# A change to a kernel

A Trainium2 kernel in raw Bass. Each change is traced through the code before it is run; then its result is given, and at the end why.

## The inputs

From the reference program:

~~~python
D_MODEL = 1024
BATCH = 1
SEQ = 512
DEPTH = 1
HEAD_DIM = 64
ATTN_WIDTH = D_MODEL // 2
N_ATTN_HEADS = ATTN_WIDTH // HEAD_DIM
N_KV_HEADS = 2
KV_WIDTH = N_KV_HEADS * HEAD_DIM
WINDOW = 128
BLOCK = 128
ROPE_THETA = 500000.0
ROTARY_DIM = HEAD_DIM // 4
POOL_WINDOWS = (2, 4, 8, 16)
N_POOL_GROUPS = len(POOL_WINDOWS)
POOL_WIDTH = D_MODEL // 2
POOL_GROUP_WIDTH = POOL_WIDTH // N_POOL_GROUPS
MIX_WIDTH = ATTN_WIDTH + POOL_WIDTH
IN_WIDTH = ATTN_WIDTH + 2 * KV_WIDTH + POOL_WIDTH
D_FF = 2816
EPS = 1e-6
DEPTH_2 = 2
CHUNK = 64
ROPE_THETA_2 = 10000.0
A_Q_HEADS = (D_MODEL // 2) // HEAD_DIM
A_KV_HEADS = A_Q_HEADS // 4
A_WINDOW = 128
A_PREV_CHUNKS = A_WINDOW // CHUNK
B_KEY_DIM = 128
B_VAL_DIM = 128
B_HEADS = (D_MODEL // 2) // B_VAL_DIM
B_BLOCK = 32
C_HEADS = D_MODEL // HEAD_DIM
C_PREV_CHUNKS = 8
REL_CLIP = 128
CONV_WIDTH = 3
A_Q_DIM = A_Q_HEADS * HEAD_DIM
A_KV_DIM = A_KV_HEADS * HEAD_DIM
B_QK_DIM = B_HEADS * B_KEY_DIM
B_V_DIM = B_HEADS * B_VAL_DIM
def setup_inputs(seed=0):
    out = dict(first_inputs(seed))
    for name, value in second_inputs(seed + 1).items():
        if name != "x":
            out[name + "_2"] = value
    return out
def setup_inputs(seed=0):
    import zlib
    import numpy as np
    out = dict(_drawn_inputs(seed))
    spreads = {}
    factors = {'sink_logits': 64.0, 'even_sinks_2': 64.0, 'hgrn_norm_w_2': 7.749, 'ffn_conv_b_2': 3.335}
    for name, (base, spread) in spreads.items():
        noise = np.random.default_rng([zlib.crc32(name.encode()), seed]).standard_normal(out[name].shape)
        drawn = base * np.exp(spread * noise) if base else spread * noise
        out[name] = jnp.asarray(drawn.astype(out[name].dtype))
    for name, factor in factors.items():
        out[name] = (out[name] * factor).astype(out[name].dtype)
    return out
~~~

## The kernel

This version passes the check below. Parts that the changes do not touch are left out, as marked.

~~~python
import concourse.bass as bass
import numpy as np
from concourse import mybir
from contextlib import ExitStack
F32 = mybir.dt.float32
F32R = mybir.dt.float32r
U32 = mybir.dt.uint32
U16 = mybir.dt.uint16
ALU = mybir.AluOpType
ACT = mybir.ActivationFunctionType
P = 128
T = 512
D = 1024
KD = D // P
F = 2816
KF = F // P
# ... lines 17 to 25 left out
PAIR = 2 * KD * P
# ... lines 27 to 31 left out
SEVEN = ("up1", "up2")
PLAIN = 6
QUAD = KD // 2 * P
XQ = KD // 2 * HALF
TAIL = 516
_VECS = [
    ("ffn1_norm", KD), ("mix_norm", KD), ("ffn2_norm", KD), ("final_norm", KD), ("norm_w_2", 8 * KD),
    ("ffn_conv_w_2", 2 * 3 * KF), ("ffn_conv_b_2", 2 * KF), ("pool_scale", 4), ("hgrn_norm_w_2", 4),
# ... lines 40 to 57 left out
STAGES = [
    Stage("up1", "in", KF, KF, "silu"), Stage("down1", "down", 2 * KD, KD, "add"),
    Stage("in1", "in", 5, 10, "weave"), Stage("out1", "in", KD // 2, 2 * KD, "weave_add", first=4),
    Stage("up2", "in", KF, KF, "silu"), Stage("down2", "down", 2 * KD, KD, "add"),
    Stage("in2", "in", 11, 22, "weave"), Stage("out2", "in", KD // 2, 2 * KD, "weave_hold", first=4),
    Stage("up3", "in", KF, KF, "conv"), Stage("down3", "down", 2 * KD, KD, "hold"),
    Stage("in3", "in", 12, 16, "stream", lead=64), Stage("out3", "in", KD // 2, 2 * KD, "split", first=4),
    Stage("up4", "in", KF, KF, "conv"), Stage("down4", "down", 2 * KD, KD, "hold"),
# ... lines 66 to 69 left out
    _s.q0, _s.g0, _s.p0 = _q, _g, _p
# ... lines 71 to 107 left out
def wait(eng, sem, count):
    if not isinstance(count, int) or count > 0:
        eng.wait_ge(sem, count)
# ... lines 111 to 116 left out
def repeat(eng, n, body, first=0, last=0):
# ... lines 118 to 129 left out
def build(nc, x_t, vecs, weights, mixer_consts, pool_tab, small_consts, pool_w, sinks, rel_bias, out_t, scratch, skew, stop=None):
# ... lines 131 to 133 left out
    with ExitStack() as ctx:
        base = nc.sbuf_base
        place = [(base + 31) // 32 * 32]
        ROOM = T * 4
# ... lines 138 to 146 left out
        act = new("act", 2 * KF * T, F32R)
# ... lines 148 to 150 left out
        raw = new("raw", 2 * PAIR)
        w_hi = new("w_hi", 2 * PAIR, F32R)
        w_lo = new("w_lo", 2 * PAIR, F32R)
# ... lines 154 to 182 left out
        act32 = at("act32", [P, KF * T], F32, act_at)
        w_sum = at("w_sum", [P, 3 * QUAD], F32, act_at + 22 * ROOM)
# ... lines 185 to 188 left out
        open_hi = at("open_hi", [P, PAIR], F32R, act_at + 8 * ROOM)
        open_lo = at("open_lo", [P, PAIR], F32R, act_at + 12 * ROOM)
# ... lines 191 to 221 left out
        raw_landed = [sem(f"raw_landed{k}") for k in range(2)]
# ... lines 223 to 336 left out
        w_summed = sem("w_summed")
        w_sum_hi_ready, w_sum_lo_ready = sem("w_sum_hi_ready"), sem("w_sum_lo_ready")
# ... lines 339 to 348 left out
        def pool_gpsimd(eng):
            for g, w in enumerate(POOL_WINDOWS):
# ... lines 351 to 354 left out
                wait(eng, pool_diff, g)
# ... lines 356 to 443 left out
        def pair_load_act(eng, step):
# ... lines 445 to 449 left out
            eng.dma_start(raw[:, q % 2 * PAIR:(q % 2 + 1) * PAIR], weights[st.name][q - st.q0]).then_inc(raw_landed[q % 2], 16)
# ... lines 451 to 474 left out
        def slot_dve(eng, i, link, between=lambda: None):
# ... lines 476 to 676 left out
        def rope_sp(sp, a, j):
# ... lines 678 to 681 left out
            wait(sp, g_rope_read, r)
# ... lines 683 to 907 left out
        def wait_act(eng, sem, count):
# ... lines 909 to 911 left out
            wait(eng, sem, count)
        def piece_of(q, p):
            n = PAIR_TILES[q] * P // 4
            return slice(q % 2 * PAIR + p * n, q % 2 * PAIR + (p + 1) * n)
# ... lines 916 to 928 left out
        def k_piece(t, q, p):
            own = t[:, q % 2 * PAIR:(q % 2 + 1) * PAIR].rearrange("p (a k) -> p a k", a=2)
            return own[:, :, p * PAIR // 8:(p + 1) * PAIR // 8]
        def open_piece(t, p):
            return t[:, :].rearrange("p (a k) -> p a k", a=2)[:, :, p * PAIR // 8:(p + 1) * PAIR // 8]
# ... lines 934 to 942 left out
        def last_part(t, q, part):
            n = LAST_TILES[1] * P // 2
            return t[:, q % 2 * PAIR + part * n:q % 2 * PAIR + (part + 1) * n]
        def tile_half(t, q, j):
            return t[:, q % 2 * PAIR + j * KD * P:q % 2 * PAIR + (j + 1) * KD * P]
        FREED = (31, 22, 23, 24, 25, 28, 26, 29, 27, 30)
        def act_hi(name, f):
            return FREED[f] if name in ("down1", "down2") and f < len(FREED) else KF + f if name in ("down1", "down2") else f
        def act_lo(name, f):
            return (16 + f) % KF if name in ("down1", "down2") else KF + f
        def own_act(f):
            return chunk(act32, (16 + f) % KF)
# ... lines 955 to 958 left out
        def quad(t, n, count=1):
            return t[:, n * QUAD:(n + count) * QUAD]
# ... lines 961 to 964 left out
        def seven_index(st, f):
            return SEVEN.index(st.name) * (KF - PLAIN) + f - PLAIN
# ... lines 967 to 969 left out
        def first_piece(t, j):
            w = KD * P // X_LOADS
            return t[:, 0:PAIR].rearrange("p (a k) -> p a k", a=2)[:, :, j * w:(j + 1) * w]
        @block.sync
        def _(sp):
            for st in stages:
                src = weights[st.name]
                def load(i, s, st=st, src=src):
                    per = 2 if st.kind == "in" else 4
                    slot = (st.q0 + s) % 2
                    wait(sp, lo_rounded, st.q0 + s - 1 + per * i)
                    if st.kind == "in":
                        n = PAIR
# ... lines 983 to 989 left out
                    if st.q0 == 0 and s == 0 and isinstance(i, int) and i == 0:
                        w = KD * T // X_LOADS
                        for j in range(X_LOADS):
                            done = raw_landed[0] if j == X_LOADS - 1 else first_landed[j]
                            sp.dma_start(first_piece(raw, j), first_piece(a, j)).then_inc(done, 16)
# ... lines 995 to 1000 left out
                    sp.dma_start(raw[:, slot * PAIR:slot * PAIR + n], a).then_inc(raw_landed[slot], 16)
# ... lines 1002 to 1048 left out
        def _(pe):
# ... lines 1050 to 1065 left out
            def product(b, hi, lo, rhs_hi, rhs_lo, start, stop, more=False):
                own = bank(b) if isinstance(b, int) else b
                pe.matmul(own, hi, rhs_hi, start=start, stop=False, skip_group_check=more)
                pe.matmul(own, hi, rhs_lo, start=False, stop=False, skip_group_check=more)
                return pe.matmul(own, lo, rhs_hi, start=False, stop=stop, skip_group_check=more)
# ... lines 1071 to 1098 left out
            def last_tile_pe(st):
                n, q = DOWNS.index(st.name), st.q0 + 2 * KD - 2
                b = 2 * ((st.g0 + KD - 1) % 2)
                for hf in range(2):
                    for f in range(KF):
# ... lines 1104 to 1112 left out
                        last = product(bank(b + hf)[:, cols(hf)], tile_of(w_hi, slot, t), tile_of(w_lo, slot, t),
                                       half_chunk(act, act_hi(st.name, f), hf), half_chunk(act, act_lo(st.name, f), hf),
                                       f == 0, f == KF - 1)
                        if hf == 1 and f == LAST_TILES[0] - 1:
                            last.then_inc(pair_done, 1)
                        if f == KF - 1:
# ... lines 1119 to 1207 left out
            def value_product(st, pair, kk, n):
                q, k, first = st.q0 + pair, 4 * (pair % 2) + kk, 2 * ((st.g0 + 1) % 2)
                b = ((6, 7, 2 - first, 3 - first), (first, first + 1, 5, 6))[pair // 2][n]
                at_ = q % 2 * PAIR + kk * T
# ... lines 1212 to 1269 left out
            def tile_of(w, slot, t):
                return w[:, slot * PAIR + t * P:slot * PAIR + (t + 1) * P]
# ... lines 1272 to 1308 left out
            def seven_pe(st, f):
                n, q = seven_index(st, f), st.q0 + f
# ... lines 1311 to 1317 left out
                def quarter(own, blocks, c, start):
                    for k in range(KD // 2):
                        x_hi = xq[:, c * XQ + k * HALF:c * XQ + (k + 1) * HALF]
                        x_lo = xq[:, (7 + c) * XQ + k * HALF:(7 + c) * XQ + (k + 1) * HALF]
                        last = product(own, *blocks[k], x_hi, x_lo, start and k == 0, k == KD // 2 - 1, more=not start)
# ... lines 1323 to 1325 left out
                if f == PLAIN:
                    pe.wait_ge(xq_ready, SEVEN.index(st.name) + 1)
# ... lines 1328 to 1330 left out
                pe.wait_ge(w_sum_lo_ready, 3 * n + 1)
# ... lines 1332 to 1334 left out
                pe.wait_ge(w_sum_lo_ready, 3 * n + 2)
                quarter(ra, of_sum(1), 5, False).then_inc(seven_done, 1)
                pe.wait_ge(seven_kept, 3 * n + 3)
                pe.wait_ge(w_sum_lo_ready, 3 * n + 3)
# ... lines 1339 to 1399 left out
            for st in stages:
# ... lines 1401 to 1410 left out
                elif st.kind == "in":
# ... lines 1412 to 1416 left out
                    def body(i, u=2, st=st, r_hi=r_hi, r_lo=r_lo, ready=ready, mixed=mixed, stats_at=stats_at, halves=halves):
                        for s in range(u):
# ... lines 1419 to 1427 left out
                            if not begins and not second and not follows:
                                wait(pe, lo_rounded, st.q0 + s + 1 + 2 * i)
                            if not (isinstance(i, int) and i < 2 and s == 0 and not mixed):
                                wait(pe, evacuated, st.g0 + s - 1 + 2 * i)
                            elif i:
                                pe.wait_ge(evacuated, st.g0)
                            for k in range(KD):
# ... lines 1435 to 1450 left out
                                if s == 0:
                                    wait(pe, ready[0], ready[1] + k + 1)
# ... lines 1453 to 1462 left out
                    if st.name in SEVEN:
                        for i in range(PLAIN // 2):
                            body(i)
                        for f in range(PLAIN, KF):
# ... lines 1467 to 1471 left out
                else:
                    a0 = KF * ("down1", "down2", "down3", "down4").index(st.name)
                    late = st.name in ("down1", "down2")
                    def body(i, st=st, a0=a0, late=late):
                        for mm in range(2):
# ... lines 1477 to 1480 left out
                            wait(pe, evacuated, st.g0 + mm - 1 + 2 * i)
                            f = 0
                            for half in range(2):
                                s = 2 * mm + half
                                slot = (st.q0 + s) % 2
                                wait(pe, lo_rounded, st.q0 + s + 1 + 4 * i)
                                if mm == 0 and not late:
                                    wait(pe, act_ready, a0 + sum(HALF_TILES[:half + 1]))
                                for t in range(HALF_TILES[half]):
                                    if late and mm == 0 and isinstance(i, int) and i == 0:
                                        pe.wait_ge(act_ready, a0 + f + 1)
                                    last = product(b, tile_of(w_hi, slot, t), tile_of(w_lo, slot, t),
                                                   chunk(act, act_hi(st.name, f)), chunk(act, act_lo(st.name, f)), f == 0, f == KF - 1)
# ... lines 1494 to 1496 left out
        def round_weights(eng, q, i, per):
            slot = q % 2
            wait(eng, raw_landed[slot], 16 * (q // 2 + 1) + 8 * per * i)
            wait(eng, pair_done, q - 1 + per * i)
            n = PAIR_TILES[q] * P
            w = slice(slot * PAIR, slot * PAIR + n)
            eng.activation(w_hi[:, w], raw[:, w], ACT.Copy).then_inc(hi_rounded, 1)
        def round_piece(eng, piece):
            if piece:
                q, p = piece
                if p == 0:
                    eng.wait_ge(raw_landed[q % 2], 16 * (q // 2 + 1))
                    eng.wait_ge(pair_done, q - 1)
                w = piece_of(q, p)
                eng.activation(w_hi[:, w], raw[:, w], ACT.Copy).then_inc(hi_piece, 1)
        def rest_piece(eng, piece):
            if piece:
# ... lines 1514 to 1516 left out
                ins = eng.tensor_tensor(w_lo[:, w], raw[:, w], w_hi[:, w].bitcast(F32), ALU.subtract)
                if p == 3:
                    ins.then_inc(lo_rounded, 1)
        def rest_weights(eng, q, i, per):
            slot = q % 2
            wait(eng, hi_rounded, whole_rounds(q) + per * i)
            n = PAIR_TILES[q] * P
            w = slice(slot * PAIR, slot * PAIR + n)
            eng.tensor_tensor(w_lo[:, w], raw[:, w], w_hi[:, w].bitcast(F32), ALU.subtract).then_inc(lo_rounded, 1)
# ... lines 1526 to 1528 left out
        def add_square(eng, r, m, parity):
            wait(eng, sq_ready, KD * r + m + 1)
            wait(eng, ssum_ready, KD * r + m)
# ... lines 1532 to 1543 left out
        def rest_x(eng, n, m, col):
            wait(eng, x_hi_ready, KD * n + m + 1)
# ... lines 1546 to 1548 left out
        def _(eng):
            def root(r):
                wait(eng, ms_ready, r + 1)
# ... lines 1552 to 1580 left out
            def break_out_act(st, bar):
                q = st.q0 + st.pairs
                for m in range(KD):
                    if m < 3:
                        round_piece(eng, (q - 1, m + 1))
                    elif m < 7:
                        if m == 3:
                            eng.wait_ge(raw_landed[q % 2], 16 * (q // 2 + 1))
                        eng.activation(open_piece(open_hi, m - 3), k_piece(raw, q, m - 3), ACT.Copy)\
# ... lines 1590 to 1597 left out
            def next_weights_piece(st, q, p):
                if p == 0:
                    eng.wait_ge(raw_landed[(q + 1) % 2], 16 * ((q + 1) // 2 + 1))
                    eng.wait_ge(pair_done, q)
                eng.activation(next_piece(w_hi, st, q + 1, p), next_piece(raw, st, q + 1, p), ACT.Copy)\
# ... lines 1603 to 1649 left out
            def break_act(st, bar):
                q = st.q0 + st.pairs
                eng.wait_ge(raw_landed[(q - 1) % 2], 16 * ((q - 1) // 2 + 1))
                eng.wait_ge(pair_done, q - 2)
                for part in range(2):
                    eng.activation(last_part(w_hi, q - 1, part), last_part(raw, q - 1, part), ACT.Copy)\
# ... lines 1656 to 1659 left out
                if not ends:
                    eng.wait_ge(raw_landed[q % 2], 16 * (q // 2 + 1))
                    eng.activation(tile_half(w_hi, q, 1), tile_half(raw, q, 1), ACT.Copy).then_inc(tile1_hi, 1)
# ... lines 1663 to 1672 left out
                eng.activation(tile_half(w_hi, q, 0), tile_half(raw, q, 0), ACT.Copy).then_inc(hi_rounded, 1)
                (value_chunks_act if st.name == "down3" else chunks_act)(st, bar, q)
            def silu(f, f0):
                eng.wait_ge(gate_ready, f0 + 1 + f)
                wait(eng, prod_ready, f0 + f)
                eng.activation(gated[:, :], gate[:, :], ACT.Silu).then_inc(gated_ready, 1)
            def round_pair_summed(st, f):
                n, q = seven_index(st, f), st.q0 + f
                eng.wait_ge(w_summed, 4 * n + 2)
                eng.wait_ge(pair_done, q - 1)
                w = slice(q % 2 * PAIR, (q % 2 + 1) * PAIR)
                eng.activation(w_hi[:, w], raw[:, w], ACT.Copy).then_inc(hi_rounded, 1)
            def round_sum(st, f, c):
                n = seven_index(st, f)
                eng.wait_ge(w_summed, 4 * n + (3, 4, 4)[c])
                if n:
                    eng.wait_ge(seven_done, 6 * (n - 1) + (3, 5, 6)[c])
                eng.activation(quad(w_sum_hi, c), quad(w_sum, c), ACT.Copy).then_inc(w_sum_hi_ready, 1)
# ... lines 1691 to 1693 left out
            def round_act(st, f, f0):
                a, name = SEVEN.index(st.name), ("down1", "down2")[SEVEN.index(st.name)]
                last = (KF - PLAIN) * (a + 1) - 1
                if f < 4:
                    eng.wait_ge(w_sum_lo_ready, 3 * (last + 1))
                elif f < 10:
                    eng.wait_ge(seven_done, 6 * last + (3, 5, 6)[(f - 4) // 2])
                else:
                    eng.wait_ge(pair_done, st.q0 + KF)
                eng.wait_ge(prod_ready, f0 + f + 1)
                eng.activation(chunk(act, act_hi(name, f)), own_act(f), ACT.Copy).then_inc(prod_hi, 1)
            def seven_act(st, f, f0):
                nxt, a = f + 1, SEVEN.index(st.name)
                if f < PLAIN:
                    if 0 < f < PLAIN - 2:
                        round_weights(eng, st.q0 + f + 2, 0, 0)
                    if f == PLAIN - 2:
                        round_pair_summed(st, PLAIN)
                        for c in range(3):
                            round_sum(st, PLAIN, c)
# ... lines 1714 to 1720 left out
                n = seven_index(st, f)
                ra, rb, _ = seven_banks(st, f)
                more = nxt < KF
                wait(eng, fourth_ready, n)
                keep(prod[:, 0:HALF], ra, 6 * n + 1)
                if more:
                    round_pair_summed(st, nxt)
                else:
                    round_weights(eng, st.q0 + KF, 0, 0)
# ... lines 1730 to 1733 left out
                if more:
                    round_sum(st, nxt, 0)
# ... lines 1736 to 1738 left out
                if more:
                    round_sum(st, nxt, 1)
                    round_sum(st, nxt, 2)
# ... lines 1742 to 1745 left out
                if not more:
                    round_weights(eng, st.q0 + KF + 1, 0, 0)
                    for j in range(8, KF):
# ... lines 1749 to 1753 left out
            for j in range(X_LOADS):
                last = j == X_LOADS - 1
                eng.wait_ge(raw_landed[0] if last else first_landed[j], 16)
                eng.activation(first_piece(w_hi, j), first_piece(raw, j), ACT.Copy).then_inc(hi_rounded if last else first_hi, 1)
# ... lines 1758 to 1760 left out
            eng.wait_ge(raw_landed[1], 16)
            for p in range(4):
                eng.activation(k_piece(w_hi, 1, p), k_piece(raw, 1, p), ACT.Copy).then_inc(hi_rounded if p == 3 else second_hi, 1)
            for m in range(KD):
                square_apart(eng, 0, m)
            for st in stages:
# ... lines 1767 to 1836 left out
                f0 = KF * ("up1", "up2", "up3", "up4").index(st.name) if st.name.startswith("up") else 0
# ... lines 1838 to 1851 left out
                def pair_step(i, s, per, st=st, f0=f0):
                    f = s + 2 * i
                    if st.evac in ("silu", "conv"):
                        next_weights(i, s, per)
                        wait(eng, gate_ready, f0 + 1 + f)
# ... lines 1857 to 1875 left out
                if st.name in SEVEN:
                    for f in range(KF):
# ... lines 1878 to 1897 left out
        def _(eng):
# ... lines 1899 to 1903 left out
            def inverse(r):
                wait(eng, std_ready, r + 1)
                eng.reciprocal(inv4, std4).then_inc(inv_ready, 1)
                wait(eng, spread, r + 1)
# ... lines 1908 to 1988 left out
            def opening_rest(st, q, p):
# ... lines 1990 to 1993 left out
                ins = eng.tensor_tensor(open_piece(open_lo, p), k_piece(raw, q, p), open_piece(open_hi, p).bitcast(F32), ALU.subtract)
# ... lines 1995 to 2025 left out
            def next_rest(st, q, p):
# ... lines 2027 to 2030 left out
                eng.tensor_tensor(next_piece(w_lo, st, q + 1, p), next_piece(raw, st, q + 1, p),
                                  next_piece(w_hi, st, q + 1, p).bitcast(F32), ALU.subtract)\
                    .then_inc(lo_rounded if p == 3 else next_lo, 1)
            def value_chunks_dve(st, bar, q):
                order = tiles_in_order(st)
                for i in range(len(order) + 2):
# ... lines 2037 to 2042 left out
                    if i == 1:
                        eng.wait_ge(hi_rounded, whole_rounds(q))
                        eng.tensor_tensor(tile_half(w_lo, q, 0), tile_half(raw, q, 0), tile_half(w_hi, q, 0).bitcast(F32),
                                          ALU.subtract).then_inc(lo_rounded, 1)
                    if i == 4:
                        evacuate_half(st, 1)
                    if 2 <= i < 6:
                        hf, m = order[i - 2]
                        rest_x_half(st, bar, m, hf)
                    if i == 5:
                        inverse_half(st, 1)
                    if i in (11, 13, 15, 17):
                        next_rest(st, q, (i - 11) // 2)
            def second_half_dve(st, bar, q):
                for m in range(1, KD + 2):
                    if m < KD:
                        scale_half(st, bar, m, 1)
                    if m >= 2:
                        rest_x_half(st, bar, m - 2, 1)
                half = KD * T // 2
                for p in range(4):
                    next_rest(st, q, p)
                    if p == 1:
                        eng.wait_ge(sq_ready, KD * (bar["stat"] + 1))
                    if p in (1, 2):
                        link(eng.tensor_tensor(squares[:, 0:half], squares[:, 0:half], squares[:, half:2 * half], ALU.add))
                        half //= 2
                eng.tensor_tensor(ssum[:, :], squares[:, 0:T], squares[:, T:2 * T], ALU.add).then_inc(ssum_ready, KD)
            def break_dve(st, bar):
                q, n = st.q0 + st.pairs, DOWNS.index(st.name)
                eng.wait_ge(last_hi, n + 1)
                eng.tensor_tensor(last_part(w_lo, q - 1, 0), last_part(raw, q - 1, 0), last_part(w_hi, q - 1, 0).bitcast(F32),
                                  ALU.subtract).then_inc(last_lo, 1)
                eng.wait_ge(pair_done, q - 2)
                own = bank(2 * ((st.g0 + KD - 2) % 2))
                if st.evac == "add":
                    to = chunk(h, KD - 2)
                    eng.scalar_tensor_tensor(to, own, st.factor, to, ALU.mult, ALU.add).then_inc(evacuated, 1)
                else:
                    eng.tensor_copy(chunk(y, KD - 2), own).then_inc(evacuated, 1)
                eng.wait_ge(hi_rounded, whole_rounds(q - 1))
                eng.tensor_tensor(last_part(w_lo, q - 1, 1), last_part(raw, q - 1, 1), last_part(w_hi, q - 1, 1).bitcast(F32),
                                  ALU.subtract).then_inc(lo_rounded, 1)
                add_square(eng, st.stat, KD - 2, 0)
                ends = bar["x_index"] is None
                if not ends:
                    eng.wait_ge(tile1_hi, n + 1)
                    link(eng.tensor_tensor(tile_half(w_lo, q, 1), tile_half(raw, q, 1), tile_half(w_hi, q, 1).bitcast(F32), ALU.subtract))
                evacuate_half(st, 0)
                inverse_half(st, 0)
                if ends:
                    for m in range(KD):
                        if m == KD - 2:
                            evacuate_half(st, 1)
                        scale_half(st, bar, m, 0)
                    inverse_half(st, 1)
                    for m in range(KD):
                        scale_half(st, bar, m, 1)
                    return
                if st.name == "down3":
                    value_chunks_dve(st, bar, q)
                    return
                for m in range(KD + 2):
                    if m < KD:
                        scale_half(st, bar, m, 0)
                    if m == 1:
                        eng.wait_ge(hi_rounded, whole_rounds(q))
                        eng.tensor_tensor(tile_half(w_lo, q, 0), tile_half(raw, q, 0), tile_half(w_hi, q, 0).bitcast(F32),
                                          ALU.subtract).then_inc(lo_rounded, 1)
                    if m == 4:
                        evacuate_half(st, 1)
                    if m == KD - 1:
                        inverse_half(st, 1)
                    if m == KD + 1:
                        scale_half(st, bar, 0, 1)
# ... lines 2118 to 2136 stand in the diff
                    .then_inc(w_sum_lo_ready, 1)
            def rest_act(st, f, f0):
                name = ("down1", "down2")[SEVEN.index(st.name)]
                eng.wait_ge(prod_hi, f0 + f + 1)
                eng.tensor_tensor(chunk(act, act_lo(name, f)), own_act(f), chunk(act, act_hi(name, f)).bitcast(F32), ALU.subtract)\
                    .then_inc(act_ready, 1)
            def gated_product(st, f, f0):
                eng.wait_ge(gated_ready, f0 + f + 1)
                if f < PLAIN:
                    eng.wait_ge(evacuated, st.g0 + f + 1)
                    eng.tensor_tensor(own_act(f), gated[:, :], up[:, :], ALU.mult).then_inc(prod_ready, 1)
                    return
                ra, _, _ = seven_banks(st, f)
                eng.wait_ge(pair_done, st.q0 + f + 1)
                eng.scalar_tensor_tensor(own_act(f)[:, 0:HALF], ra, -1.0, gated[:, 0:HALF], ALU.mult, ALU.mult).then_inc(evacuated, 1)
                eng.wait_ge(fourth_ready, seven_index(st, f) + 1)
                eng.scalar_tensor_tensor(own_act(f)[:, HALF:T], up[:, HALF:T], -1.0, gated[:, HALF:T], ALU.mult, ALU.mult)\
                    .then_inc(prod_ready, 1)
            def scaled_quarters(st):
                for k in range(KD):
                    own = chunk(h, k).rearrange("p (a t) -> p a t", a=2)
                    by = rstd[:, :].rearrange("p (a t) -> p a t", a=2)
                    c, j = 2 * (k // 4), k % 4
                    to = xq32[:, xq_lo_at(c, 2)].rearrange("p (a k t) -> p a k t", a=2, k=KD // 2)[:, :, j, :]
                    ins = eng.scalar_tensor_tensor(to, own, column(vec, COL[("ffn1_norm", "ffn2_norm")[SEVEN.index(st.name)]] + k), by,
                                                   ALU.mult, ALU.mult)
                link(ins)
            def sum_quarters(st):
                x11, x21, x12, x22, s2, s1, s4 = (xq32[:, xq_lo_at(c)] for c in range(7))
                link(eng.tensor_tensor(s1, x22, x21, ALU.subtract))
                link(eng.scalar_tensor_tensor(s2, s1, -1.0, x11, ALU.mult, ALU.subtract))
                eng.tensor_tensor(x21, x11, x21, ALU.subtract)
                eng.scalar_tensor_tensor(s4, x12, -1.0, s2, ALU.mult, ALU.subtract).then_inc(xq_sum, 1)
            def rest_quarters(st):
                a = SEVEN.index(st.name)
                for j, c in enumerate((0, 2, 4, 6)):
                    count = min(2, 7 - c)
                    eng.wait_ge(xq_hi_ready, 4 * a + j + 1)
                    ins = eng.tensor_tensor(xq[:, xq_lo_at(c, count)], xq32[:, xq_lo_at(c, count)],
                                            xq[:, xq_hi_at(c, count)].bitcast(F32), ALU.subtract)
                ins.then_inc(xq_ready, 1)
            def seven_dve(st, f, f0):
                if f < PLAIN:
                    b = 5 if f == 0 else 2 * ((st.g0 + f) % 2)
                    eng.wait_ge(pair_done, st.q0 + f + 1)
                    eng.tensor_tensor(gate[:, :], bank(b), rstd[:, :], ALU.mult).then_inc(gate_ready, 1)
                    wait(eng, prod_ready, f0 + f)
                    eng.tensor_tensor(up[:, :], bank(b + 1), rstd[:, :], ALU.mult).then_inc(evacuated, 1)
# ... lines 2185 to 2191 stand in the diff
                    gated_product(st, f, f0)
                    if f == 1:
                        scaled_quarters(st)
                        sum_quarters(st)
                    if f == 3:
                        rest_quarters(st)
                    return
                n, nxt = seven_index(st, f), f + 1
                ra, rb, rc = seven_banks(st, f)
# ... lines 2201 to 2211 stand in the diff
                else:
                    for j in range(3):
                        rest_act(st, j, f0)
                eng.wait_ge(seven_kept, 3 * n + 3)
                eng.wait_ge(seven_done, 6 * n + 5)
                wait(eng, prod_ready, f0 + f)
                eng.tensor_tensor(up[:, HALF:T], ra, prod[:, HALF:T], ALU.add).then_inc(fourth_ready, 1)
                if more:
                    rest_sum(st, nxt, 1)
                else:
                    for j in range(3, 6):
                        rest_act(st, j, f0)
                eng.wait_ge(seven_done, 6 * n + 6)
                eng.tensor_tensor(gate[:, HALF:T], rb, up[:, 0:HALF], ALU.add).then_inc(gate_ready, 1)
                if more:
                    rest_sum(st, nxt, 2)
            def seven_last_dve(st, f0):
                gated_product(st, KF - 1, f0)
                for j in range(6, 8):
                    rest_act(st, j, f0)
                rest_weights(eng, st.q0 + KF + 1, 0, 0)
                for j in range(8, KF):
                    rest_act(st, j, f0)
            eng.memset(sq[:, 0:2 * P], 0.0).then_inc(warm_clear, 1)
            eng.memset(lbs[:, :], EPS)
            link(eng.memset(shifted[:, 0:2], 0.0))
            for j in range(X_LOADS):
                last = j == X_LOADS - 1
                if last:
                    eng.wait_ge(hi_rounded, 1)
                else:
                    eng.wait_ge(first_hi, j + 1)
                eng.tensor_tensor(first_piece(w_lo, j), first_piece(raw, j), first_piece(w_hi, j).bitcast(F32), ALU.subtract)\
                    .then_inc(lo_rounded if last else first_lo, 1)
                for m in range(j * KD // X_LOADS, (j + 1) * KD // X_LOADS):
                    rest_x(eng, 0, m, COL["ffn1_norm"])
            for p in range(4):
                if p < 3:
                    eng.wait_ge(second_hi, p + 1)
                else:
                    eng.wait_ge(hi_rounded, whole_rounds(1))
                eng.tensor_tensor(k_piece(w_lo, 1, p), k_piece(raw, 1, p), k_piece(w_hi, 1, p).bitcast(F32), ALU.subtract)\
                    .then_inc(lo_rounded if p == 3 else second_lo, 1)
            sum_squares(eng, 0, link)
            for st in stages:
                if st.name in IN:
                    a = IN.index(st.name)
                    end = KD * st.groups
                    if a:
                        hgrn_begin_dve(eng, link)
                    for g in range(1, end + 1):
                        if a and g == 26:
                            eng.wait_ge(std_ready, st.stat + 1)
                            eng.reciprocal(inv4, std4).then_inc(inv_ready, 1)
                        if g == (8, 31)[a]:
                            if a == 0:
                                eng.wait_ge(std_ready, st.stat + 1)
                                eng.reciprocal(inv4, std4).then_inc(inv_ready, 1)
                                eng.wait_ge(sink_landed, 16)
                                link(eng.tensor_scalar(neg_sink, sink_col, -1.0, None, ALU.mult))
                                eng.memset(gate[:, :], 1.0)
                                eng.wait_ge(pair_done, st.q0)
                                link(eng.memset(csum[:, 0:PAD + 1], 0.0))
                            eng.wait_ge(spread, st.stat + 1)
                            eng.tensor_copy(rstd[:, :], bank(STATS_BANK)).then_inc(rstd_ready, 1)
                            eng.wait_ge(rstd_ready, (2, 4)[a])
                        if a and g == 34:
                            hgrn_clear_dve(eng, link)
                        if g % KD == 0 and (a == 0 or g >= 4 * KD):
                            for j in (0, 1, 2, 3) if a and g == 4 * KD else (g // KD - 1,):
                                wait_tile(eng, st, j)
                                b = {2: TURN_BANK, 3: TURN_BANK + 1, 4: 3}.get(j if a else 0, 2 * ((st.g0 + j) % 2))
                                eng.tensor_tensor(tile_at(a, j), bank(b), rstd[:, :], ALU.mult).then_inc(evacuated, 1)
                                if a == 0 and j in (0, 1, 3):
                                    eng.wait_ge(evacuated, st.g0 + j + 1)
# ... lines 2287 to 2381 left out
                f0 = KF * ("up1", "up2", "up3", "up4").index(st.name) if st.name.startswith("up") else 0
                conv0 = KF * (st.name == "up4")
# ... lines 2384 to 2398 left out
                def pair_step(i, s, per, st=st, f0=f0, conv0=conv0, layer=layer):
                    f = s + 2 * i
                    b = 2 * ((st.g0 + s) % 2) if st.kind == "in" else 2 * ((st.g0 + s // 2) % 2)
                    if isinstance(i, int) and i == 0 and s == 0 and st.evac in ("silu", "conv"):
                        b = 5
                    done = st.q0 + s + 1 + per * i
                    if st.evac in ("silu", "conv"):
                        wait(eng, pair_done, done)
                        if st.evac == "silu":
                            eng.tensor_tensor(gate[:, :], bank(b), rstd[:, :], ALU.mult).then_inc(gate_ready, 1)
                            eng.tensor_tensor(up[:, :], bank(b + 1), rstd[:, :], ALU.mult).then_inc(evacuated, 1)
                        else:
                            eng.tensor_tensor(shifted[:, 2:], bank(b), rstd[:, :], ALU.mult).then_inc(u_ready, 1)
                            eng.tensor_tensor(up[:, :], bank(b + 1), rstd[:, :], ALU.mult).then_inc(evacuated, 1)
                            cw = COL["ffn_conv_w_2"] + layer * 3 * KF
                            tap = [column(vec, cw + j * KF + f) for j in range(3)]
                            cb = column(vec, COL["ffn_conv_b_2"] + layer * KF + f)
                            wait(eng, u_ready, conv0 + 1 + f)
                            eng.tensor_scalar(prod[:, :], shifted[:, 2:], tap[2], cb, ALU.mult, ALU.add)\
                                .then_inc(conv_a, 1)
                            wait(eng, conv_a, conv0 + 1 + f)
                            eng.scalar_tensor_tensor(gate[:, :], shifted[:, 1:T + 1], tap[1], prod[:, :], ALU.mult, ALU.add)\
                                .then_inc(conv_b, 1)
                            wait(eng, conv_b, conv0 + 1 + f)
                            eng.scalar_tensor_tensor(gate[:, :], shifted[:, 0:T], tap[0], gate[:, :], ALU.mult, ALU.add)\
                                .then_inc(gate_ready, 1)
                        next_weights(i, s, per)
                        wait(eng, gated_ready, f0 + 1 + f)
                        wait(eng, evacuated, st.g0 + s + 1 + 2 * i)
                        eng.tensor_tensor(prod[:, :], gated[:, :], up[:, :], ALU.mult).then_inc(prod_ready, 1)
                    elif st.evac == "project":
                        wait(eng, pair_done, done)
                        out = chunk(proj, f, 2 * T).rearrange("p (a t) -> p a t", a=2)
                        both = bank(b, 2).rearrange("p (a t) -> p a t", a=2)
                        eng.tensor_tensor(out, both, rstd[:, None, :].to_broadcast([P, 2, T]), ALU.mult)\
                            .then_inc(evacuated, 1)
                    elif st.kind == "in" or s % 2:
                        wait_act(eng, pair_done, done)
                        ms = [2 * s + 4 * i, 2 * s + 1 + 4 * i] if st.kind == "in" else [s // 2 + 2 * i]
                        for k, m in enumerate(ms):
                            if st.evac == "add":
                                ins = eng.scalar_tensor_tensor(chunk(h, m), bank(b + k), st.factor, chunk(h, m), ALU.mult, ALU.add)
                            else:
                                ins = eng.tensor_copy(chunk(y, m), bank(b + k))
                        ins.then_inc(evacuated, 1)
                        for k, m in enumerate(ms):
                            if st.x_index is not None:
                                rest_x(eng, st.x_index, m, st.next_norm)
                            add_square(eng, st.stat, m, k if st.kind == "in" else s // 2)
                    if st.evac not in ("silu", "conv"):
                        next_weights(i, s, per)
                    if st.evac in ("silu", "conv"):
                        wait(eng, prod_hi, f0 + 1 + f)
                        eng.tensor_tensor(chunk(act, KF + f), prod[:, :], chunk(act, f).bitcast(F32), ALU.subtract)\
                            .then_inc(act_ready, 1)
                if st.name in SEVEN:
                    for f in range(KF):
                        seven_dve(st, f, f0)
                    seven_last_dve(st, f0)
                elif st.woven:
                    pass
                elif st.kind == "in":
                    def body(i, u=2, st=st):
                        for s in range(u):
                            pair_step(i, s, 2)
                    repeat(eng, st.pairs // 2, body, first=int(st.evac != "hold"), last=1)
                    if st.pairs % 2:
                        body(st.pairs // 2, u=1)
                else:
                    def body(i, st=st):
                        for s in range(4):
                            if isinstance(i, int) and i == KD // 2 - 1 and s and st.name in DOWNS:
                                continue
                            pair_step(i, s, 4)
                    repeat(eng, KD // 2, body, last=1)
                if st.name in DOWNS:
# ... lines 2475 to 2480 stand in the diff
            eng.dma_start(tiny[0:16, 240:242], rel_bias[:, 0:2]).then_inc(table_landed, 16)
            eng.wait_ge(table_landed, 32)
            eng.tensor_copy(shifted[0:16, 2:2 + 3 * P], tiny[0:16, 240:241].to_broadcast([16, 3 * P])).then_inc(far_ready, 1)
            eng.wait_ge(far_ready, 1)
            eng.dma_start(scratch[:, 0:3 * P], shifted[0:16, 2:2 + 3 * P]).then_inc(table_landed, 16)
            eng.wait_ge(table_landed, 48)
# ... lines 2487 to 2492 stand in the diff
                    stream_gpsimd(eng)
                if st.name in IN:
                    eng.wait_ge(pair_done, st.q0)
                    a = IN.index(st.name)
                    eng.dma_start(mconst[:, :], mixer_consts[a]).then_inc(const_landed, 16)
                    if a == 0:
                        eng.memset(swapped[:, :], 0.0).then_inc(swap_clear, 1)
                        eng.dma_start(ptab[:, :], pool_tab).then_inc(tab_landed, 16)
                        eng.dma_start(pw[:, :], pool_w).then_inc(tab_landed, 16)
                if st.name == "in1":
                    pool_gpsimd(eng)
                if st.name in HALVED and BARRIERS[st.name]["kind"] == "post":
                    bar, n = BARRIERS[st.name], HALVED.index(st.name)
                    tail = bar["x_index"] is None
                    for hf, m in tiles_in_order(st):
                        if tail and (m % 2 if hf else m % 3 == 2):
                            continue
                        if hf:
                            eng.wait_ge(scaled_ready, bar["h0"] - 8 + m + 1)
                        else:
                            eng.wait_ge(a_scaled, KD * (n - 1) + m + 1)
                        own = half_chunk(h, m, hf)
                        done = tail_pool if tail else h_ready if hf else a_h
                        eng.tensor_tensor(own, own, (tail_product(m, hf) if tail else (gate, gated)[m % 2])[:, cols(hf)], ALU.add)\
                            .then_inc(done, 1)
            if stop is not None:
                eng.wait_ge(evacuated, stages[-1].g0 + stages[-1].groups)
                if stages[-1].name in BARRIERS:
                    eng.wait_ge(h_ready, BARRIERS[stages[-1].name]["h0"] + KD)
                eng.dma_start(out_t, h[:, :]).then_inc(out_landed, 16)
                eng.wait_ge(out_landed, 16)
def lay_out(inputs):
    a = {k: np.asarray(v) for k, v in inputs.items()}
    feat = lambda v: v.reshape(-1, P).T
    x_t = a["x"][0].T.reshape(KD, P, T).transpose(1, 0, 2).reshape(P, KD * T)
    vecs = np.concatenate([feat(a[n].reshape(-1)) for n, _ in _VECS], axis=1)
    def tiles(w):
        k, m = w.shape
        return w.reshape(k // P, P, m // P, P).transpose(2, 1, 0, 3).reshape(m // P, P, k)
    def pairs(t):
        return t.reshape(-1, 2, P, t.shape[-1]).transpose(0, 2, 1, 3).reshape(-1, P, 2 * t.shape[-1])
    def split(t, first, order):
        t = t.reshape(-1, P, KD, P)[:, :, order].reshape(-1, P, D)
        both = [t[:, :, :first * P], t[:, :, first * P:]]
        cols = [b.transpose(1, 0, 2).reshape(P, -1) for b in both]
        return np.concatenate(cols, axis=1).reshape(P, -1, PAIR).transpose(1, 0, 2)
    def twin(g, u):
        return pairs(np.stack([tiles(g), tiles(u)], axis=1).reshape(2 * KF, P, D))
    w = {}
    w["up1"] = twin(a["ffn1_w_gate"][0], a["ffn1_w_up"][0])
    w["down1"] = tiles(a["ffn1_w_down"][0])
    w["in1"] = pairs(tiles(a["w_in"][0])[IN1_ORDER])
    w["out1"] = split(tiles(a["w_out"][0]), BY["out1"].first, [4, 5, 6, 7, 0, 1, 2, 3])
    w["up2"] = twin(a["ffn2_w_gate"][0], a["ffn2_w_up"][0])
    w["down2"] = tiles(a["ffn2_w_down"][0])
    w["in2"] = pairs(tiles(a["even_w_in_2"][0])[IN2_ORDER])
    w["out2"] = split(tiles(a["even_w_out_2"][0]), BY["out2"].first, [4, 5, 6, 7, 0, 1, 2, 3])
    w["up3"] = twin(a["ffn_w_up_2"][0][:, :F], a["ffn_w_up_2"][0][:, F:])
    w["down3"] = tiles(a["ffn_w_down_2"][0])
    values = a["odd_w_in_2"][0][:, 2 * D:].reshape(2, 4, P, 2, T).transpose(3, 0, 2, 1, 4).reshape(4, P, PAIR)
    w["in3"] = np.concatenate([values, pairs(tiles(a["odd_w_in_2"][0][:, :2 * D])[IN3_ORDER])])
    w["out3"] = split(tiles(a["odd_w_out_2"][0]), BY["out3"].first, [0, 1, 2, 3, 4, 5, 6, 7])
    w["up4"] = twin(a["ffn_w_up_2"][1][:, :F], a["ffn_w_up_2"][1][:, F:])
    w["down4"] = tiles(a["ffn_w_down_2"][1])
    arrays = {"x_t": x_t, "vecs": vecs, **{f"w_{n}": v for n, v in w.items()}}
    arrays["pool_w"] = a["pool_w"][0].transpose(1, 0, 2).reshape(P, 4 * P)
    arrays["sinks"] = np.concatenate([a["sink_logits"][0], a["even_sinks_2"][0]]).reshape(1, 16)
    arrays["rel_bias"] = a["odd_rel_bias_2"][0][:, ::-1]
    return arrays
def shape_constants():
    t = np.arange(T, dtype=np.float32)
    p = np.arange(P)
    eye = np.eye(P, dtype=np.float32)
    def rotary(theta, dim, head=64):
# ... lines 2567 to 2613 left out
~~~

## The check

Each version is built for the chip and then run in the instruction-level simulator with its race detector on. The run must end, and the outputs must be finite and agree with the reference within bounds. A version can fail by a data race, a semaphore race, a deadlock, NaN or inf, wrong values, a read of memory that it has not written, or a refusal by the build. The simulator fills memory that was never written with NaN and refuses most reads of bytes that still belong to an earlier tile.

## Change 1, to the kernel above

~~~diff
--- before.py
+++ after.py
@@ -2118,19 +2118,6 @@
                     if m >= 2:
                         rest_x_half(st, bar, m - 2, 0)
                 second_half_dve(st, bar, q)
-            def sum_pair(st, f):
-                n, q = seven_index(st, f), st.q0 + f
-                own = raw[:, q % 2 * PAIR:(q % 2 + 1) * PAIR]
-                g1, g2, u1, u2 = (quad(own, k) for k in range(4))
-                eng.wait_ge(raw_landed[q % 2], 16 * (q // 2 + 1))
-                wait(eng, w_sum_lo_ready, 3 * n)
-                eng.tensor_tensor(quad(w_sum, 1), g1, u1, ALU.add).then_inc(w_summed, 1)
-                eng.wait_ge(w_summed, 4 * n + 1)
-                eng.tensor_tensor(u1, u1, u2, ALU.add).then_inc(w_summed, 1)
-                eng.wait_ge(w_summed, 4 * n + 2)
-                eng.tensor_tensor(quad(w_sum, 0), g1, u1, ALU.add).then_inc(w_summed, 1)
-                eng.wait_ge(w_summed, 4 * n + 3)
-                eng.tensor_tensor(quad(w_sum, 2), quad(w_sum, 0), g2, ALU.add).then_inc(w_summed, 1)
             def rest_sum(st, f, c):
                 eng.wait_ge(w_sum_hi_ready, 3 * seven_index(st, f) + c + 1)
                 eng.tensor_tensor(quad(w_sum_lo, c), quad(w_sum, c), quad(w_sum_hi, c).bitcast(F32), ALU.subtract)\
@@ -2185,7 +2172,7 @@
                     if 0 < f < PLAIN - 2:
                         rest_weights(eng, st.q0 + f + 2, 0, 0)
                     if f == PLAIN - 2:
-                        sum_pair(st, PLAIN)
+                        eng.wait_ge(w_summed, 4 * seven_index(st, PLAIN) + 4)
                         rest_weights(eng, st.q0 + PLAIN, 0, 0)
                         for c in range(3):
                             rest_sum(st, PLAIN, c)
@@ -2201,11 +2188,11 @@
                 more = nxt < KF
                 if f > PLAIN:
                     gated_product(st, f - 1, f0)
-                if more:
-                    sum_pair(st, nxt)
                 eng.wait_ge(seven_kept, 3 * n + 1)
                 eng.wait_ge(seven_done, 6 * n + 2)
                 eng.tensor_tensor(gate[:, 0:HALF], rc, prod[:, 0:HALF], ALU.add)
+                if more:
+                    eng.wait_ge(w_summed, 4 * n + 8)
                 rest_weights(eng, st.q0 + nxt, 0, 0)
                 if more:
                     rest_sum(st, nxt, 0)
@@ -2475,6 +2462,19 @@
                     break_dve(st, BARRIERS[st.name])
         @block.gpsimd
         def _(eng):
+            def sum_pair(st, f):
+                n, q = seven_index(st, f), st.q0 + f
+                own = raw[:, q % 2 * PAIR:(q % 2 + 1) * PAIR]
+                g1, g2, u1, u2 = (quad(own, k) for k in range(4))
+                eng.wait_ge(raw_landed[q % 2], 16 * (q // 2 + 1))
+                wait(eng, w_sum_lo_ready, 3 * n)
+                eng.tensor_tensor(quad(w_sum, 1), g1, u1, ALU.add).then_inc(w_summed, 1)
+                eng.wait_ge(w_summed, 4 * n + 1)
+                eng.tensor_tensor(u1, u1, u2, ALU.add).then_inc(w_summed, 1)
+                eng.wait_ge(w_summed, 4 * n + 2)
+                eng.tensor_tensor(quad(w_sum, 0), g1, u1, ALU.add).then_inc(w_summed, 1)
+                eng.wait_ge(w_summed, 4 * n + 3)
+                eng.tensor_tensor(quad(w_sum, 2), quad(w_sum, 0), g2, ALU.add).then_inc(w_summed, 1)
             eng.wait_ge(x_landed[X_LOADS], 16)
             eng.dma_start(sink_col, sinks.to_broadcast([P, 16])).then_inc(sink_landed, 16)
             eng.dma_start(scratch[:, 3 * P:5 * P], rel_bias[:, 1:257]).then_inc(table_landed, 16)
@@ -2487,6 +2487,9 @@
             eng.dma_start(skew.rearrange("h (p w) -> h p w", w=5 * P + 1)[:, :, 0:5 * P],
                           scratch[:, None, :].to_broadcast([16, P, 5 * P])).then_inc(table_landed, 16)
             for st in stages:
+                if st.name in SEVEN:
+                    for f in range(PLAIN, KF):
+                        sum_pair(st, f)
                 if st.name == "in3":
                     eng.wait_ge(pair_done, st.q0)
                     eng.dma_start(mask3[:, :], mixer_consts[2][:, 2 * T:2 * T + P]).then_inc(const_landed, 16)
~~~

### Trace

1. Hunks, in order.
- Hunk 1 removes `sum_pair` from the VectorE block: four adds on `raw`, `w_sum`; semaphores `raw_landed`, `w_sum_lo_ready`, `w_summed`.
- Hunk 2 replaces the call at `f == PLAIN - 2` with a wait for `w_summed` ≥ 4n+4.
- Hunk 3 removes `sum_pair(st, nxt)` and adds a wait for `w_summed` ≥ `4 * n + 8` before `rest_weights`.
- Hunk 4 defines the same `sum_pair` in the GpSimd block.
- Hunk 5 calls it for f = 6..21 in stages up1 and up2.

2. Legality. All operands are fp32 in SBUF. `QUAD` = 512, `PAIR` = 2048, so four quads fill a slot. Each instruction uses the same partitions in and out, and consecutive dependent adds are separated by `w_summed` waits. The fourth add is followed by the next call's wait on `w_sum_lo_ready` ≥ 3n, which follows `round_sum` waiting on `w_summed` 4(n−1)+4. These are chained.

3. Counts. n = 0..15 for up1, 16..31 for up2; four increments each. VectorE at up1 f=4 waits for 4: all of pair 6. At f=6, n=0, it waits for 8: all of pair 7 (index 1). At f=20, n=14, 64: pair 21 (index 15). At f=21 `more` is false. For up2, f=4 waits 68. These match the increments.

4. In-place write of `u1` in `raw`. Does anything read it early? `round_pair_summed` waits `w_summed` ≥ 4n+2; `rest_weights` follows the new wait for 4n+4. The reload of the slot waits `lo_rounded` ≥ q−1 for pair q, so pair q−2's `rest_weights` is done, which follows all four GpSimd adds. `raw_landed` cannot overshoot, since the next load into the slot sits behind the same chain. Closed by the new waits.

5. `w_sum` reuse within a stage. Call n waits `w_sum_lo_ready` ≥ 3n, incremented by `rest_sum`, which waits `w_sum_hi_ready` from ScalarE's `round_sum`. Both readers of index n−1 have finished.

6. Deadlock? Pair 7's sum needs load 7 (`lo_rounded` ≥ 6, `rest_weights` of pair 5 at f=3) and `w_sum_lo_ready` ≥ 3 (f=4). VectorE waits for it at f=6. For middle n=8 (f=14): call 9 needs `w_sum_lo_ready` ≥ 27, given by `rest_sum(st, nxt, 2)` at f=13. On ScalarE, `keep(prod[:, 0:HALF], ...)` precedes `round_pair_summed`. GpSimd's own preamble and the in1 work lie before or after in stage order; up1's sums do not depend on them. No cycle appears in the printed lines.

7. Aliasing of `w_sum`. It lies at `act_at + 22 * ROOM`, 3·512·4 = 6144 bytes = 3 ROOM, which is chunks 22, 23, 24 of `act`. `FREED` gives `act_hi` f=1,2,3 → 22, 23, 24. Writes to them in `round_act` for f<4 wait `w_sum_lo_ready` ≥ 3·(last+1) = 48 in up1, so they follow the last sum. Down1's matmuls on TensorE then read those chunks as `act_hi`.

8. First write of up2, call n=16, q = up2.q0+6. Is it ordered after down1's reads of chunks 22–24? It waits on `raw_landed` for pair q and `w_sum_lo_ready` ≥ 48 (met at end of up1). The load of q waits `lo_rounded` ≥ q−1, that is `rest_weights` of pair q0+4, issued by VectorE at up2 f=2 after `wait_ge(pair_done, st.q0 + 3)`. That `pair_done` comes from TensorE matmuls in up2, and the Trainium skill, "TensorE: Matmul & The Clock Gate", states matmuls start and end in program order. So down1, in1 and out1 matmul reads are complete. VectorE's own earlier accesses were issued before that instruction.

9. How far did the write move? Before, it was issued by VectorE at f=4, after `pair_done` ≥ q0+5. Now it can run after f=2's `rest_weights`, while pairs q0+3 and q0+4 compute. What touches chunks 22–24 in that window? `own_act(f)` for f<6 is chunk 16+f = 16..21, below 22. `open_hi`/`open_lo` take ROOM 8–16. The placement of `xq`, `xq32`, `w_sum_hi`, `w_sum_lo` and the right-hand operands `r_hi`/`r_lo` of the plain pairs is in lines left out; the printed lines show no overlap.

10. Same for up1, n=0: `wait(eng, w_sum_lo_ready, 0)` is skipped; the load of pair 6 waits `lo_rounded` ≥ 5, pair 4's rest at f=2. The first write is to `quad(w_sum, 1)`; each quad is written before it is read (quad 0 by the third add, read by the fourth).

11. Removed waits. VectorE loses the `raw_landed` wait; its read of `raw` in `rest_weights` now follows `hi_rounded` and `w_summed`, both downstream of GpSimd's `raw_landed` wait. It loses `w_sum_lo_ready` ≥ 3n and the `w_summed` self-waits. `rest_sum` writes `w_sum_lo` after `w_sum_hi_ready`, which follows `seven_done` of index n−1. At f>6 the `gate[:, 0:HALF]` write now comes next after `gated_product`, which reads `gated`, `ra`, `up`, not `gate`; ScalarE's read of `gate` is done by `gated_ready`. The previous `gate[:, HALF:T]` write is disjoint. At f=4 the neighbours touch `up`, ordered by `evacuated` in `gated_product`, and `w_lo`.

12. Values: the same fp32 adds in the same order, so results agree.

13. Weighing. No fault follows from the printed lines. The riskiest new access is the earlier GpSimd write to `quad(w_sum, 1)` at n=16 over chunk 23, closed by `eng.wait_ge(raw_landed[q % 2], ...)` through `lo_rounded` and `pair_done`. The residual risk is a race with an unprinted alias. The version is expected to pass.

Verdict before the run: it passes the check (chance of passing: 77 in 100).

### Result

The version passed the check. It also gave the right result on a Trainium2 chip.

## Why change 1 passed

A near version failed with a data race:

~~~text
RaceCondition: Single-core race (core 0)
WRITE(raw_52) without proper synchronization with prior op READ(raw_52) which is Pool instruction #14, but this WRITE is only synchronized with Pool instructions through #13. The current op is SDMA packets on HWDGE queue of SP (qSPDynamicHW) engines 0,1,2,3,4,5,6,7,8,9,10,11,12,13,14,15 (#16 on engine 0).
Prior Instruction I-16837 :  PL TensorTensor wait:S[w_summed]>=2 out=[dt.float32@w_sum_75_set:[[1536, 128], [1, 512]]] in=[dt.float32@raw_52_set:[[4096, 128], [1, 512]], dt.float32@raw_52_set+1024:[[4096, 128], [1, 512]]] op=AluOpType.add  update:S[w_summed]++1
[cut]
~~~

From that version to this one:

~~~diff
--- before.py
+++ after.py
@@ -2173,4 +2173,5 @@
                         rest_weights(eng, st.q0 + f + 2, 0, 0)
                     if f == PLAIN - 2:
+                        eng.wait_ge(w_summed, 4 * seven_index(st, PLAIN) + 4)
                         rest_weights(eng, st.q0 + PLAIN, 0, 0)
                         for c in range(3):
@@ -2191,4 +2192,6 @@
                 eng.wait_ge(seven_done, 6 * n + 2)
                 eng.tensor_tensor(gate[:, 0:HALF], rc, prod[:, 0:HALF], ALU.add)
+                if more:
+                    eng.wait_ge(w_summed, 4 * n + 8)
                 rest_weights(eng, st.q0 + nxt, 0, 0)
                 if more:
~~~

Moving `sum_pair` to GpSimd takes its reads of `raw` out of VectorE's queue, where they stood ahead of `rest_weights`. The weakest place is the reload of the `raw` slot. In the printed lines, SP's `load` waits only on `wait(sp, lo_rounded, st.q0 + s - 1 + per * i)`, and `lo_rounded` is incremented by `rest_weights`. Through `hi_rounded`, `rest_weights` is ordered only after `round_pair_summed`, which waits for `w_summed` ≥ 4n+2, two adds of four. The third add (`g1`, `u1`) and the fourth (`g2`) still read `raw`.

The near version shows this. The message names a Pool add that waits `w_summed>=2`, writes `w_sum` and reads `raw` at offsets 0 and 1024: the third add at n = 0. An SP DMA, likely the load of pair 8 into slot 0, overwrites `raw` while synchronized only through the preceding Pool instruction.

The two added lines close it. `eng.wait_ge(w_summed, 4 * seven_index(st, PLAIN) + 4)` gives 4 in up1 and 68 in up2; `eng.wait_ge(w_summed, 4 * n + 8)` covers pair f+1. Both precede `rest_weights`, so `lo_rounded` rises only after all four adds.

The rule comes from the code's semaphore chain and the Trainium skill, "Trainium Architecture — The Big Picture": engines synchronize only through semaphores. Where nothing else orders the overwrite after the readers, a buffer's release signal must therefore follow every reader.

The trace in hindsight. Step 4 decided it: the reload waits on `lo_rounded`, and `rest_weights` follows the new wait for all four GpSimd adds. Step 13 named the `w_sum` write at n = 16 as riskiest, whereas the near run puts the live risk at the `raw` reload. Step 6 is false in one clause: up1's sums do depend on GpSimd's preamble, since they stand behind its waits on `x_landed` and `table_landed` in the same instruction stream; its conclusion of no cycle held. Step 9 rested on left-out placements of `xq`, `xq32`, `w_sum_hi` and `w_sum_lo`; steps 6 and 8 rested partly on the unprinted loop around `load`. The pass shows that the race detector found no such alias and that the run ended.

To carry over. When a reader of a double-buffered DMA destination moves to another engine, find the semaphore that releases the slot for reload and check that its increment follows the moved code's last read, not only the result that the next consumer needs.
